# A change to a kernel

A Trainium2 kernel in Tile for eight cores. Each change is traced through the code before it is run; then its result is given, and at the end why.

## The inputs

From the reference program:

~~~python
D_MODEL = 1024
BATCH = 1
SEQ = 1024
DEPTH = 2
N_A = DEPTH // 2
N_B = DEPTH - N_A
LRU_WIDTH = D_MODEL
LRU_HEADS = 8
LRU_BLOCK = LRU_WIDTH // LRU_HEADS
LRU_CONV = 4
LRU_C = 8.0
N_HEADS = 8
HEAD_DIM = D_MODEL // N_HEADS
Q_BLOCK = 128
D_FF = 3 * D_MODEL
FFN_CONV = 3
DN_ALPHA = (2 * DEPTH) ** 0.25
DN_BETA = (8 * DEPTH) ** -0.25
LN_EPS = 1e-5
kernel_name = "yoco_rglru_stickbreak_convffn_deepnorm"
_drawn_inputs = setup_float32
def setup_float32(seed: int = 0) -> dict:
    key = jax.random.key(0)
    ks = jax.random.split(key, 24)
    f32 = jnp.float32
    def nrm(k, shape, fan_in, gain=1.0):
        return jax.random.normal(k, shape, f32) * (gain * fan_in ** -0.5)
    def small(k, shape):
        return 0.01 * jax.random.normal(k, shape, f32)
    W, HD = LRU_WIDTH, N_HEADS * HEAD_DIM
    u = jax.random.uniform(ks[8], (N_A, W), f32, minval=0.9, maxval=0.999)
    s = u ** (1.0 / LRU_C)
    lru_a_param = jnp.log(s) - jnp.log1p(-s)
    kv_w = jnp.concatenate([nrm(ks[11], (D_MODEL, HD), D_MODEL),
                            nrm(ks[12], (D_MODEL, HD), D_MODEL, DN_BETA)], axis=1)
    return {
        "x": jax.random.normal(ks[0], (BATCH, SEQ, D_MODEL), f32),
        "lru_w_in": nrm(ks[1], (N_A, D_MODEL, 2 * W), D_MODEL),
        "lru_b_in": small(ks[2], (N_A, 2 * W)),
        "lru_conv_w": nrm(ks[3], (N_A, LRU_CONV, W), LRU_CONV),
        "lru_conv_b": small(ks[4], (N_A, W)),
        "lru_w_gates": nrm(ks[5], (N_A, LRU_HEADS, LRU_BLOCK, 2 * LRU_BLOCK), LRU_BLOCK),
        "lru_b_gates": small(ks[6], (N_A, LRU_HEADS, 2 * LRU_BLOCK)),
        "lru_a_param": lru_a_param,
        "lru_w_out": nrm(ks[9], (N_A, W, D_MODEL), W, DN_BETA),
        "lru_b_out": small(ks[10], (N_A, D_MODEL)),
        "kv_w": kv_w,
        "attn_w_q": nrm(ks[13], (N_B, D_MODEL, HD), D_MODEL),
        "attn_w_out": nrm(ks[14], (N_B, HD, D_MODEL), HD, DN_BETA),
        "ffn_w_up": nrm(ks[15], (DEPTH, D_MODEL, 2 * D_FF), D_MODEL),
        "ffn_conv_w": nrm(ks[16], (DEPTH, FFN_CONV, 2 * D_FF), FFN_CONV),
        "ffn_conv_b": small(ks[17], (DEPTH, 2 * D_FF)),
        "ffn_w_down": nrm(ks[18], (DEPTH, D_FF, D_MODEL), D_FF, DN_BETA),
        "ln_g": 1.0 + small(ks[19], (DEPTH, 2, D_MODEL)),
        "ln_b": small(ks[20], (DEPTH, 2, D_MODEL)),
    }
def setup_float32(seed=0):
    import zlib
    import numpy as np
    out = dict(_drawn_inputs(seed))
    spreads = {}
    factors = {'lru_b_in': 4.072,
     'lru_conv_b': 4.596,
     'lru_b_gates': 62.106,
     'lru_b_out': 7.919,
     'ffn_conv_b': 8.0,
     'ln_g': 2.688,
     'ln_b': 2.768}
    for name, (base, spread) in spreads.items():
        noise = np.random.default_rng([zlib.crc32(name.encode()), seed]).standard_normal(out[name].shape)
        drawn = base * np.exp(spread * noise) if base else spread * noise
        out[name] = __import__('jax').numpy.asarray(drawn.astype(out[name].dtype))
    for name, factor in factors.items():
        out[name] = (out[name] * factor).astype(out[name].dtype)
    return out
def setup_inputs():
    return {k: jnp.asarray(v).astype(jnp.bfloat16) for k, v in setup_float32(0).items()}
~~~

## The kernel

This version passes the check below. Lines that stand in the diff are not repeated here, as marked.

~~~python
from concourse import mybir
import concourse.bass as bass
from concourse.masks import make_identity
A = mybir.ActivationFunctionType
O = mybir.AluOpType
# ... lines 6 to 11 stand in the diff
NH = 2
HT = 512
ON = 64
SCALE = 128 ** -0.5
def input_shard_spec():
    c = ("core_a", "core_b", "hbm")
    return {
        "lru_conv_w": (None, None, c),
        "lru_conv_b": (None, c),
        "lru_w_gates": (None, c, None, None),
        "lru_b_gates": (None, c, None),
        "lru_a_param": (None, c),
        "attn_w_q": (None, None, c),
    }
def kernel(tc, ins, outs):
    nc = tc.nc
    out = outs[0][0]
    x = ins["x"][0]
    V, S, T, P, SY = nc.vector, nc.scalar, nc.tensor, nc.gpsimd, nc.sync
    import contextlib
    with contextlib.ExitStack() as es:
        cp = es.enter_context(tc.sbuf_pool(name="const", bufs=1))
        wp = es.enter_context(tc.sbuf_pool(name="wts", bufs=1))
        ap = es.enter_context(tc.sbuf_pool(name="act", bufs=1))
        tp = es.enter_context(tc.sbuf_pool(name="tmp", bufs=2))
        ps = es.enter_context(tc.psum_pool(name="ps", bufs=1))
        pid = SY.partition_id()
        def psum(tag, bufs, shape, dt=F32):
# ... lines 40 to 47 stand in the diff
        def load_x(b):
# ... lines 49 to 73 stand in the diff
        for h in range(NH):
            SY.dma_start(out=xo_r[h * 64:(h + 1) * 64, :], in_=x[bass.ds(pid * 64 + h * 512, 64), :])
        SY.dma_start(out=stg2[0:6], in_=ins["ffn_conv_w"].rearrange("l k (h n) -> (l k) h n", h=2)[:, :, bass.ds(pid * 384, 384)])
        SY.dma_start(out=stg2[6:8], in_=ins["ffn_conv_b"].rearrange("l (h n) -> l h n", h=2)[:, :, bass.ds(pid * 384, 384)])
        flight = []
        DEP = mybir.DependencyInfo(mybir.DependencyClass.Sync, mybir.DependencyReason.DATA)
        def wload(dst, src, depth=2):
            d = SY.dma_start(out=dst, in_=src)
            if len(flight) >= depth:
                tc.add_manual_dep(d.ins, flight[-depth].ins.name, DEP, reason="load pacing")
            flight.append(d)
        def load_k(dst, src, step):
            n = dst.shape[1]
            for a in range(0, n, step):
                wload(dst[:, a:a + step], src[:, a:a + step])
        w_out = wp.tile([128, 8, 1024], BF, name="w_out", tag="w_1k")
        load_k(w_out, ins["lru_w_out"][0].rearrange("(a p) n -> p a n", p=128), 2)
        w_up, w_dn = [None, None], [None, None]
        def load_up(l):
            t = wp.tile([128, 8, 2, 384], BF, name=f"w_up{l}", tag="w_up")
            v = ins["ffn_w_up"][l].rearrange("(a p) (h n) -> p a h n", p=128, h=2)
            for a in range(0, 8, 4):
                for h in range(2):
                    wload(t[:, a:a + 4, h, :], v[:, a:a + 4, h, bass.ds(pid * 384, 384)])
            w_up[l] = t
        def load_dn(l):
            t = wp.tile([128, 24, 1024], BF, name=f"w_dn{l}", tag="w_dn", bufs=1)
            load_k(t, ins["ffn_w_down"][l].rearrange("(a p) n -> p a n", p=128), 2)
            w_dn[l] = t
        load_up(0)
        load_dn(0)
        w_q = wp.tile([128, 8, 128], BF, name="w_q")
        wload(w_q[:], ins["attn_w_q"][0].rearrange("(a p) n -> p a n", p=128))
        w_kv = wp.tile([128, 8, 2, 128], BF, name="w_kv", tag="w_in")
        kv_v = ins["kv_w"].rearrange("(a p) (h n) -> p a h n", p=128, h=2)
        for h in range(2):
            wload(w_kv[:, :, h, :], kv_v[:, :, h, bass.ds(pid * 128, 128)])
        w_o = wp.tile([128, 8, 1024], BF, name="w_o", tag="w_1k")
        load_k(w_o, ins["attn_w_out"][0].rearrange("(a p) n -> p a n", p=128), 2)
        load_up(1)
        ones = cp.tile([128, 128], BF, name="ones")
        P.memset(ones[:], 1.0 / 1024)
        maskneg = cp.tile([128, 128], BF, name="maskneg")
        P.memset(maskneg[:], 0.0)
        P.affine_select(out=maskneg[:], in_=maskneg[:], pattern=[[-1, 128]], compare_op=O.is_gt,
# ... lines 119 to 267 stand in the diff
            return par2[:, hh * 3 + j, l * 3 + k:l * 3 + k + 1]
        def cb(l, hh, j):
# ... lines 270 to 436 stand in the diff
~~~

## The check

Each version is built for the chip and then run in the instruction-level simulator with its race detector on. The run must end, and the outputs must be finite and agree with the reference within bounds. A version can fail by a data race, a semaphore race, a deadlock, NaN or inf, wrong values, a read of memory that it has not written, or a refusal by the build. The simulator fills memory that was never written with NaN and refuses most reads of bytes that still belong to an earlier tile. Tile gives a tile its slot at its first write; tiles of one tag take their slots in the order in which the code first writes them, while other ready work may be reordered; a deadlock over slots is found when the kernel is built.

## Change 1, to the kernel above

~~~diff
--- before.py
+++ after.py
@@ -6,6 +6,7 @@
 BF = mybir.dt.bfloat16
 F32 = mybir.dt.float32
 I32 = mybir.dt.int32
+E = mybir.EngineType
 GROUPS = [list(range(8))]
 ALPHA = 4 ** 0.25
 EPS = 1e-5
@@ -40,8 +41,16 @@
             return ps.tile(shape, dt, name=tag, tag=tag, bufs=bufs)
         def mmt():
             return psum("mm", 4, [128, 512])
+        def tps():
+            return psum("tp", 2, [128, 8, 128], BF)
+        es.enter_context(tc.manual_schedule(engines={E.PE, E.Activation, E.DVE, E.Pool}))
         warm = cp.tile([128, 512], BF, name="warm")
         V.memset(warm[:], 0.5)
+        def keep_warm(n):
+            if n:
+                pw = mmt()
+                for _ in range(n):
+                    T.matmul(pw[:], lhsT=warm[:, 0:128], rhs=warm[:], start=True, stop=True)
         ident = cp.tile([128, 128], BF, name="ident")
         make_identity(nc, ident[:])
         xr = []
@@ -49,25 +58,25 @@
             t = ap.tile([128, 1024], BF, name=f"xr{b}", tag="xr", bufs=6)
             SY.dma_start(out=t[:], in_=x[b * 128:(b + 1) * 128, :])
             xr.append(t)
+        stgA = cp.tile([10, 128], BF, name="stgA")
+        stgB = cp.tile([72, 128], BF, name="stgB")
+        stg2 = cp.tile([8, 2, 384], BF, name="stg2")
+        S.dma_start(out=stgA[2:6, :], in_=ins["lru_conv_w"][0])
+        S.dma_start(out=stgA[6:7, :], in_=ins["lru_conv_b"][:, :])
+        S.dma_start(out=stgA[7:9, :], in_=ins["lru_b_gates"][0, 0].rearrange("(h n) -> h n", h=2))
+        S.dma_start(out=stgA[9:10, :], in_=ins["lru_a_param"][:, :])
+        SY.dma_start(out=stgA[0:2, :], in_=ins["lru_b_in"][0].rearrange("(h n) -> h n", h=2)[:, bass.ds(pid * 128, 128)])
         for b in range(4):
             load_x(b)
         w_in = wp.tile([128, 8, 2, 128], BF, name="w_in", tag="w_in")
         win_v = ins["lru_w_in"][0].rearrange("(a p) (h n) -> p a h n", p=128, h=2)
         for h in (1, 0):
             SY.dma_start(out=w_in[:, :, h, :], in_=win_v[:, :, h, bass.ds(pid * 128, 128)])
-        stg1 = cp.tile([128, 128], BF, name="stg1")
-        stg2 = cp.tile([8, 2, 384], BF, name="stg2")
-        P.memset(stg1[:], 0.0)
-        SY.dma_start(out=stg1[0:2, :], in_=ins["lru_b_in"][0].rearrange("(h n) -> h n", h=2)[:, bass.ds(pid * 128, 128)])
-        P.dma_start(out=stg1[2:6, :], in_=ins["lru_conv_w"][0])
-        P.dma_start(out=stg1[6:7, :], in_=ins["lru_conv_b"][:, :])
-        P.dma_start(out=stg1[7:9, :], in_=ins["lru_b_gates"][0, 0].rearrange("(h n) -> h n", h=2))
-        P.dma_start(out=stg1[9:10, :], in_=ins["lru_a_param"][:, :])
         wg = wp.tile([128, 256], BF, name="wg")
         P.dma_start(out=wg[:], in_=ins["lru_w_gates"][0, 0])
-        P.dma_start(out=stg1[10:18, :], in_=ins["lru_b_out"][0].rearrange("(a n) -> a n", a=8))
-        P.dma_start(out=stg1[18:50, :], in_=ins["ln_g"].rearrange("l i (a n) -> (l i a) n", a=8))
-        P.dma_start(out=stg1[50:82, :], in_=ins["ln_b"].rearrange("l i (a n) -> (l i a) n", a=8))
+        P.dma_start(out=stgB[0:8, :], in_=ins["lru_b_out"][0].rearrange("(a n) -> a n", a=8))
+        P.dma_start(out=stgB[8:40, :], in_=ins["ln_g"].rearrange("l i (a n) -> (l i a) n", a=8))
+        P.dma_start(out=stgB[40:72, :], in_=ins["ln_b"].rearrange("l i (a n) -> (l i a) n", a=8))
         for b in range(4, 8):
             load_x(b)
         xo_r = ap.tile([128, 1024], BF, name="xo_r", tag="xr", bufs=6)
@@ -119,149 +128,167 @@
                         fill=-1e30, base=0, channel_multiplier=1)
         zeros = cp.tile([128, 1], F32, name="zeros")
         P.memset(zeros[:], 0.0)
-        def tps():
-            return psum("tp", 1, [128, 8, 128], BF)
-        pw = mmt()
-        for _ in range(10):
-            T.matmul(pw[:], lhsT=warm[:, 0:128], rhs=warm[:], start=True, stop=True)
-        xT = [ap.tile([128, 8, HT], BF, name=f"xT{h}", tag=f"xgB{h}") for h in range(NH)]
-        def transpose_x(b):
-            pt = tps()
-            for a in range(8):
-                T.transpose(pt[:, a], xr[b][:, a * 128:(a + 1) * 128], ident[:])
-            dst = xT[b // 4][:, :, (b % 4) * 128:(b % 4) * 128 + 128]
-            V.tensor_copy(out=dst[:, 0:4], in_=pt[:, 0:4])
-            S.copy(out=dst[:, 4:8], in_=pt[:, 4:8])
-        for b in range(4):
-            transpose_x(b)
-        par = cp.tile([128, 96], F32, name="par")
-        par2 = cp.tile([128, 6, 8], F32, name="par2")
-        pt = tps()
-        T.transpose(pt[:, 0], stg1[:], ident[:])
-        V.tensor_copy(out=par[:], in_=pt[:, 0, 0:96])
-        B_Y, B_X, CW, CB, BGI, BGR, APM, BO, LG, LB = 0, 1, 2, 6, 7, 8, 9, 10, 18, 50
-        def col(i, n=1):
-            return par[:, i:i + n]
-        der = cp.tile([128, 8], F32, name="der")
-        S.activation(out=der[:, 2:3], in_=col(APM), func=A.Softplus, scale=-1.0)
-        V.tensor_scalar(out=der[:, 0:1], in0=der[:, 2:3], scalar1=-8.0, scalar2=None, op0=O.mult)
-        V.tensor_scalar(out=der[:, 1:2], in0=der[:, 2:3], scalar1=-4.0, scalar2=None, op0=O.mult)
-        V.tensor_scalar(out=der[:, 3:5], in0=par[:, BGI:BGI + 2], scalar1=0.5, scalar2=None, op0=O.mult)
-        V.scalar_tensor_tensor(out=der[:, 5:6], in0=col(B_X), scalar=col(CW + 3), in1=col(CB), op0=O.mult, op1=O.add)
-        xb = tp.tile([128, 4 + 1024], F32, name="xb", tag="pb")
-        P.memset(xb[:, 0:4], 0.0)
-        hs = tp.tile([128, 1024], F32, name="hs", tag="m_a")
-        lru_src = [ap.tile([128, 8, ON], BF, name=f"lru_src{h}", tag=f"f_src{h}0") for h in range(NH)]
+        xb = ap.tile([128, 3 + 1024], BF, name="xb")
+        P.memset(xb[:, 0:3], 0.0)
         comm = {}
         def open_comm(bufs, n):
             cm = tc.collective(replica_groups=GROUPS, shared_outs=[b[:] for b in bufs], sems=n)
             comm["cm"], comm["cc"], comm["i"] = cm, cm.__enter__(), 0
         def close_comm():
             comm["cm"].__exit__(None, None, None)
-        def alltoall(dst, src, **kw):
+        def exchange(dst, src, **kw):
             cc = comm["cc"]
             sem = cc.sems[comm["i"]]
             comm["i"] += 1
             n = cc.remote_dma_broadcast_einops(dst, src, remote_sem=sem, **kw)
             cc.wait_inc(sem, n, acquire=[dst])
-        lru = {}
-        def lru_in(h):
-            px = mmt()
-            py = mmt()
+        xT = [ap.tile([128, 8, HT], BF, name=f"xT{h}", tag=f"xgB{h}") for h in range(NH)]
+        def transpose_x(b, split):
+            pt = tps()
+            for a in range(8):
+                T.transpose(pt[:, a], xr[b][:, a * 128:(a + 1) * 128], ident[:])
+            dst = xT[b // 4][:, :, (b % 4) * 128:(b % 4) * 128 + 128]
+            V.tensor_copy(out=dst[:, 0:4], in_=pt[:, 0:4])
+            if split:
+                S.copy(out=dst[:, 4:8], in_=pt[:, 4:8])
+            else:
+                V.tensor_copy(out=dst[:, 4:8], in_=pt[:, 4:8])
+        parA = cp.tile([128, 10], F32, name="parA")
+        parB = cp.tile([128, 72], F32, name="parB")
+        par2 = cp.tile([128, 6, 8], F32, name="par2")
+        B_Y, B_X, CW, CB, BGI, BGR, APM = 0, 1, 2, 6, 7, 8, 9
+        LG, LB = 8, 40
+        def col(i, n=1):
+            return parA[:, i:i + n]
+        der = cp.tile([128, 8], F32, name="der")
+        dg = cp.tile([128, 4, 128], BF, name="dg")
+        def params_a():
+            pt = tps()
+            T.transpose(pt[:, 0, 0:10], stgA[:], ident[0:10, 0:10])
+            V.tensor_copy(out=parA[:], in_=pt[:, 0, 0:10])
+            S.activation(out=der[:, 2:3], in_=col(APM), func=A.Softplus, scale=-1.0)
+            V.tensor_scalar(out=der[:, 3:5], in0=parA[:, BGI:BGI + 2], scalar1=0.5, scalar2=None, op0=O.mult)
+            for k in range(4):
+                V.tensor_scalar(out=dg[:, k], in0=ident[:], scalar1=col(CW + k), scalar2=None, op0=O.mult)
+            V.tensor_scalar(out=der[:, 1:2], in0=der[:, 2:3], scalar1=-4.0, scalar2=None, op0=O.mult)
+        def params_b():
+            pt = tps()
+            T.transpose(pt[:, 0, 0:72], stgB[:], ident[0:72, 0:72])
+            V.tensor_copy(out=parB[:], in_=pt[:, 0, 0:72])
+            V.tensor_scalar(out=parB[:, LG:LG + 32], in0=parB[:, LG:LG + 32], scalar1=0.375, scalar2=None, op0=O.mult)
+            pt = tps()
+            for i in range(6):
+                T.transpose(pt[:, 0, i * 8:i * 8 + 8], stg2[:, i // 3, (i % 3) * 128:(i % 3) * 128 + 128], ident[0:8, 0:8])
+            V.tensor_copy(out=par2[:].rearrange("p a b -> p (a b)"), in_=pt[:, 0, 0:48])
+        hs = tp.tile([128, 1024], F32, name="hs", tag="m_a", bufs=3)
+        lru_src = [ap.tile([128, 8, ON], BF, name=f"lru_src{h}", tag=f"f_src{h}0") for h in range(NH)]
+        L = [{}, {}]
+        def lru_p(h, hh):
+            p = mmt()
             for k in range(8):
-                T.matmul(px[:], lhsT=w_in[:, k, 1], rhs=xT[h][:, k], start=(k == 0), stop=(k == 7))
-            for k in range(8):
-                T.matmul(py[:], lhsT=w_in[:, k, 0], rhs=xT[h][:, k], start=(k == 0), stop=(k == 7))
-            o = 4 + h * HT
-            S.activation(out=xb[:, o:o + HT], in_=px[:], func=A.Identity, bias=col(B_X))
-            acc = tp.tile([128, HT], F32, name="acc_l", tag="acc", bufs=5)
-            S.activation(out=acc[:], in_=px[:], func=A.Identity, bias=der[:, 5:6], scale=col(CW + 3))
-            for k in range(3):
-                xc = tp.tile([128, HT], BF, name="xc", tag="ob", bufs=5) if k == 2 else None
-                V.scalar_tensor_tensor(out=(xc if k == 2 else acc)[:], in0=xb[:, o - 3 + k:o - 3 + k + HT],
-                                       scalar=col(CW + k), in1=acc[:], op0=O.mult, op1=O.add)
-            yg = tp.tile([128, HT], BF, name="yg", tag="ob", bufs=5)
-            S.activation(out=yg[:], in_=py[:], func=A.Gelu_apprx_tanh, bias=col(B_Y))
-            gi, gr = mmt(), mmt()
-            T.matmul(gr[:], lhsT=wg[:, 128:256], rhs=xc[:], start=True, stop=True)
-            T.matmul(gi[:], lhsT=wg[:, 0:128], rhs=xc[:], start=True, stop=True)
+                T.matmul(p[:], lhsT=w_in[:, k, hh], rhs=xT[h][:, k], start=(k == 0), stop=(k == 7))
+            L[h]["yx"[hh]] = p
+        def lru_xb(h):
+            S.activation(out=xb[:, 3 + h * HT:3 + (h + 1) * HT], in_=L[h]["x"][:], func=A.Identity, bias=col(B_X))
+        def lru_conv(h):
+            p = mmt()
+            for k in range(4):
+                T.matmul(p[:], lhsT=dg[:, k], rhs=xb[:, h * HT + k:h * HT + k + HT], start=(k == 0), stop=(k == 3))
+            xc = tp.tile([128, HT], BF, name="xc", tag="ob", bufs=5)
+            S.activation(out=xc[:], in_=p[:], func=A.Identity, bias=col(CB))
+            L[h]["xc"] = xc
+        def lru_gates(h):
+            gr, gi = mmt(), mmt()
+            T.matmul(gr[:], lhsT=wg[:, 128:256], rhs=L[h]["xc"][:], start=True, stop=True)
+            T.matmul(gi[:], lhsT=wg[:, 0:128], rhs=L[h]["xc"][:], start=True, stop=True)
+            L[h]["gr"], L[h]["gi"] = gr, gi
+        def lru_act1(h):
             tr = tp.tile([128, HT], F32, name="tr", tag="acc", bufs=5)
-            S.activation(out=tr[:], in_=gr[:], func=A.Tanh, bias=der[:, 4:5], scale=0.5)
+            S.activation(out=tr[:], in_=L[h]["gr"][:], func=A.Tanh, bias=der[:, 4:5], scale=0.5)
+            av = tp.tile([128, HT], F32, name="av", tag="acc", bufs=5)
+            S.activation(out=av[:], in_=tr[:], func=A.Exp, bias=der[:, 1:2], scale=der[:, 1:2])
             ti = tp.tile([128, HT], F32, name="ti", tag="acc", bufs=5)
-            S.activation(out=ti[:], in_=gi[:], func=A.Tanh, bias=der[:, 3:4], scale=0.5)
-            av = tp.tile([128, HT], F32, name="av", tag="acc", bufs=5)
-            a2 = tp.tile([128, HT], F32, name="a2", tag="acc", bufs=5)
-            S.activation(out=a2[:], in_=tr[:], func=A.Exp, bias=der[:, 0:1], scale=der[:, 0:1])
-            S.activation(out=av[:], in_=tr[:], func=A.Exp, bias=der[:, 1:2], scale=der[:, 1:2])
-            S.activation(out=a2[:], in_=a2[:], func=A.Relu, bias=1.0, scale=-1.0)
+            S.activation(out=ti[:], in_=L[h]["gi"][:], func=A.Tanh, bias=der[:, 3:4], scale=0.5)
+            V.scalar_tensor_tensor(out=tr[:], in0=av[:], scalar=-1.0, in1=av[:], op0=O.mult, op1=O.mult)
+            V.tensor_scalar(out=tr[:], in0=tr[:], scalar1=1.0, scalar2=0.0, op0=O.add, op1=O.max)
+            gx = tp.tile([128, HT], F32, name="gx", tag="wt")
+            V.scalar_tensor_tensor(out=gx[:], in0=ti[:], scalar=1.0, in1=L[h]["xc"][:], op0=O.add, op1=O.mult)
+            L[h].update(a2=tr, av=av, gx=gx)
+        def lru_act2(h):
+            a2, gx = L[h]["a2"], L[h]["gx"]
             S.activation(out=a2[:], in_=a2[:], func=A.Sqrt, scale=0.25)
             if h == 0:
                 V.memset(a2[:, 0:1], 0.5)
-            gx = tp.tile([128, HT], F32, name="gx", tag="wt")
-            V.scalar_tensor_tensor(out=gx[:], in0=ti[:], scalar=1.0, in1=xc[:], op0=O.add, op1=O.mult)
+            yg = tp.tile([128, HT], BF, name="yg", tag="ob", bufs=5)
+            S.activation(out=yg[:], in_=L[h]["y"][:], func=A.Gelu_apprx_tanh, bias=col(B_Y))
             V.tensor_tensor(out=gx[:], in0=gx[:], in1=a2[:], op=O.mult)
             hv = hs[:, h * HT:(h + 1) * HT]
-            V.tensor_tensor_scan(out=hv, data0=av[:], data1=gx[:],
+            V.tensor_tensor_scan(out=hv, data0=L[h]["av"][:], data1=gx[:],
                                  initial=(0.0 if h == 0 else hs[:, HT - 1:HT]), op0=O.mult, op1=O.add)
             V.tensor_tensor(out=lru_src[h][:].rearrange("p a b -> p (a b)"), in0=hv, in1=yg[:], op=O.mult)
-            alltoall(lru_dst[h][:], lru_src[h][:], rearrange="R p S f -> S p R f")
-        def new_state(name):
-            return ap.tile([128, 8, ON], F32, name=name, tag="xres", bufs=4)
+            exchange(lru_dst[h][:], lru_src[h][:], rearrange="R p S f -> S p R f")
         MAGIC = 0x5F3759DF
-        def layernorm(pm, xres, idx, nm, slot=lambda a: a):
-            yb = tp.tile([128, 8, ON], BF, name="yb")
-            V.tensor_tensor(out=yb[:], in0=pm[:], in1=xres[:], op=O.add)
-            sq = tp.tile([128, 8, ON], BF, name="sq")
-            V.tensor_tensor(out=sq[:], in0=yb[:], in1=yb[:], op=O.mult)
-            st = psum("st", 1, [128, 2, ON])
-            for a in range(8):
-                T.matmul(st[:, 0], lhsT=ones[:], rhs=yb[:, a], start=(a == 0), stop=(a == 7))
-            for a in range(8):
-                T.matmul(st[:, 1], lhsT=ones[:], rhs=sq[:, a], start=(a == 0), stop=(a == 7))
-            m2 = tp.tile([128, ON], F32, name="m2")
-            S.activation(out=m2[:], in_=st[:, 0], func=A.Square)
-            xc = tp.tile([128, 8, ON], F32, name="xcen")
-            V.tensor_tensor(out=xc[:], in0=yb[:], in1=st[:, 0].unsqueeze(1).to_broadcast([128, 8, ON]), op=O.subtract)
-            vv = tp.tile([128, ON], F32, name="vv")
-            V.scalar_tensor_tensor(out=vv[:], in0=st[:, 1], scalar=EPS, in1=m2[:], op0=O.add, op1=O.subtract)
-            V.tensor_scalar(out=vv[:], in0=vv[:], scalar1=EPS, scalar2=None, op0=O.max)
-            r0 = tp.tile([128, ON], I32, name="r0")
-            V.tensor_scalar(out=r0[:], in0=vv[:].bitcast(I32), scalar1=-0.5, scalar2=float(MAGIC), op0=O.mult, op1=O.add)
-            rs = r0[:].bitcast(F32)
-            q = tp.tile([128, ON], F32, name="q")
-            for it in range(2):
-                V.tensor_tensor(out=q[:], in0=rs, in1=rs, op=O.mult)
-                V.scalar_tensor_tensor(out=q[:], in0=q[:], scalar=-0.5, in1=vv[:], op0=O.mult, op1=O.mult)
-                rn = tp.tile([128, ON], F32, name="rn", bufs=3)
-                V.scalar_tensor_tensor(out=rn[:], in0=q[:], scalar=1.5, in1=rs, op0=O.add, op1=O.mult)
-                rs = rn[:]
-            V.tensor_tensor(out=xc[:], in0=xc[:], in1=rs.unsqueeze(1).to_broadcast([128, 8, ON]), op=O.mult)
-            xn = ap.tile([128, 8, ON], BF, name=nm, tag="xn", bufs=4)
-            for a in range(8):
-                g, b = col(LG + idx * 8 + a), col(LB + idx * 8 + a)
-                if a % 2:
-                    S.activation(out=xn[:, slot(a)], in_=xc[:, a], func=A.Identity, bias=b, scale=g)
-                else:
-                    V.tensor_scalar(out=xn[:, slot(a)], in0=xc[:, a], scalar1=g, scalar2=b, op0=O.mult, op1=O.add)
-            return xn
+        class Norm:
+            def __init__(self, pm, res, idx, nm, slot=lambda a: a):
+                self.pm, self.res, self.idx, self.nm, self.slot = pm, res, idx, nm, slot
+            def sums(self):
+                self.yb = tp.tile([128, 8, ON], BF, name="yb")
+                self.sq = tp.tile([128, 8, ON], BF, name="sq")
+                yb, sq = self.yb, self.sq
+                for g in range(2):
+                    r = slice(g * 4, g * 4 + 4)
+                    V.scalar_tensor_tensor(out=yb[:, r], in0=self.res[:, r], scalar=ALPHA, in1=self.pm[:, r], op0=O.mult, op1=O.add)
+                S.activation(out=sq[:, 0:4], in_=yb[:, 0:4], func=A.Square)
+                V.tensor_tensor(out=sq[:, 4:8], in0=yb[:, 4:8], in1=yb[:, 4:8], op=O.mult)
+            def stats(self):
+                self.st = psum("tp", 2, [128, 8, ON])
+                for i, t in ((0, self.yb), (1, self.sq)):
+                    for a in range(8):
+                        T.matmul(self.st[:, i], lhsT=ones[:], rhs=t[:, a], start=(a == 0), stop=(a == 7))
+            def apply(self):
+                st, yb, idx = self.st, self.yb, self.idx
+                m2 = tp.tile([128, ON], F32, name="m2")
+                S.activation(out=m2[:], in_=st[:, 0], func=A.Square)
+                xc = tp.tile([128, 8, ON], F32, name="xcen")
+                V.tensor_tensor(out=xc[:], in0=yb[:], in1=st[:, 0].unsqueeze(1).to_broadcast([128, 8, ON]), op=O.subtract)
+                vv = tp.tile([128, ON], F32, name="vv")
+                V.scalar_tensor_tensor(out=vv[:], in0=st[:, 1], scalar=EPS, in1=m2[:], op0=O.add, op1=O.subtract)
+                V.tensor_scalar(out=vv[:], in0=vv[:], scalar1=EPS, scalar2=None, op0=O.max)
+                r0 = tp.tile([128, ON], I32, name="r0")
+                V.tensor_scalar(out=r0[:], in0=vv[:].bitcast(I32), scalar1=-0.5, scalar2=float(MAGIC), op0=O.mult, op1=O.add)
+                rs = r0[:].bitcast(F32)
+                t = tp.tile([128, ON], F32, name="t")
+                V.tensor_tensor(out=t[:], in0=rs, in1=rs, op=O.mult)
+                V.tensor_tensor(out=t[:], in0=t[:], in1=vv[:], op=O.mult)
+                V.scalar_tensor_tensor(out=t[:], in0=t[:], scalar=-10.0 / 3, in1=t[:], op0=O.add, op1=O.mult)
+                V.scalar_tensor_tensor(out=t[:], in0=t[:], scalar=5.0, in1=rs, op0=O.add, op1=O.mult)
+                V.tensor_tensor(out=xc[:], in0=xc[:], in1=t[:].unsqueeze(1).to_broadcast([128, 8, ON]), op=O.mult)
+                xn = ap.tile([128, 8, ON], BF, name=f"xn{self.nm}", tag="xn", bufs=4)
+                for a in (0, 5, 1, 6, 2, 7, 3, 4):
+                    g, b = parB[:, LG + idx * 8 + a:LG + idx * 8 + a + 1], parB[:, LB + idx * 8 + a:LB + idx * 8 + a + 1]
+                    if a > 4:
+                        S.activation(out=xn[:, self.slot(a)], in_=xc[:, a], func=A.Identity, bias=b, scale=g)
+                    else:
+                        V.tensor_scalar(out=xn[:, self.slot(a)], in0=xc[:, a], scalar1=g, scalar2=b, op0=O.mult, op1=O.add)
+                self.xn = xn
+                return xn
         gdst = [None, None]
         def new_gdst(nm, ab):
             for h in range(NH):
                 gdst[h] = ap.tile([128, 8, 8, ON], BF, name=f"{nm}{h}", tag=f"xg{ab}{h}")
             return list(gdst)
-        def gather(xn, nm, h):
-            xg = gdst[h]
-            alltoall(xg[:], xn[:], repeat="R p a f -> S p a R f")
-            return xg
-        def residual(xn, nm, bias=None):
-            r = new_state(nm)
-            P.tensor_scalar(out=r[:], in0=xn[:], scalar1=ALPHA, scalar2=None, op0=O.mult)
-            return r
-        def proj_out(w, src, nk):
+        def gather(ln, h):
+            xn = ln.apply()
+            exchange(gdst[h][:], xn[:], repeat="R p a f -> S p a R f")
+            return xn
+        def proj_out(w, src, nk, bias=None):
             pm = psum("acc", 2, [128, 8, ON])
             for a in range(8):
                 for k in range(nk):
-                    T.matmul(pm[:, a], lhsT=w[:, k, a * 128:(a + 1) * 128], rhs=src(k), start=(k == 0), stop=(k == nk - 1))
+                    T.matmul(pm[:, a], lhsT=w[:, k, a * 128:(a + 1) * 128], rhs=src(k), start=(k == 0),
+                             stop=(k == nk - 1 and bias is None))
+                if bias is not None:
+                    T.matmul(pm[:, a], lhsT=bias, rhs=ident[0:72, a:a + 1].to_broadcast([72, ON]), start=False, stop=True)
             return pm
         ffn_h = {}
         def cw(l, k, hh, j):
@@ -270,167 +297,290 @@
             return par2[:, hh * 3 + j, 6 + l:7 + l]
         def f_bufs(l):
             return [[ap.tile([128, 8, ON], BF, name=f"f_dst{l}{h}{j}", tag=f"f_dst{h}{j}") for j in range(3)] for h in range(NH)]
-        def ffn_up(l, h, xg, fdst, js):
-            for j in js:
+        class Up:
+            def __init__(self, l, h, j, xg, fdst):
+                self.a = (l, h, j, xg, fdst)
+                self.pu, self.ob = [None, None], [None, None]
+            def mm(self, hh):
+                l, h, j, xg, fdst = self.a
+                pu = mmt()
+                for k in range(8):
+                    T.matmul(pu[:], lhsT=w_up[l][:, k, hh, j * 128:(j + 1) * 128], rhs=xg[:, k], start=(k == 0), stop=(k == 7))
+                self.pu[hh] = pu
+            def conv(self, hh):
+                l, h, j, xg, fdst = self.a
+                pu = self.pu[hh]
+                acc = tp.tile([128, HT], F32, name="acc_f", tag="acc", bufs=5)
+                S.activation(out=acc[:], in_=pu[:], func=A.Identity, bias=cb(l, hh, j), scale=cw(l, 2, hh, j))
+                if h == 0:
+                    hist = ap.tile([128, 2], F32, name=f"hist{l}{hh}{j}")
+                    S.copy(out=hist[:], in_=pu[:, HT - 2:HT])
+                    ffn_h[l, hh, j] = hist
+                else:
+                    hist = ffn_h[l, hh, j]
+                    for c, k, f in ((0, 1, 1), (0, 0, 0), (1, 0, 1)):
+                        S.activation(out=acc[:, c:c + 1], in_=hist[:, f:f + 1], func=A.Identity, scale=cw(l, k, hh, j), bias=acc[:, c:c + 1])
+                ob = tp.tile([128, HT], BF, name="ob", bufs=5)
+                V.scalar_tensor_tensor(out=acc[:, 1:HT], in0=pu[:, 0:HT - 1], scalar=cw(l, 1, hh, j), in1=acc[:, 1:HT], op0=O.mult, op1=O.add)
+                V.scalar_tensor_tensor(out=ob[:, 2:HT], in0=pu[:, 0:HT - 2], scalar=cw(l, 0, hh, j), in1=acc[:, 2:HT], op0=O.mult, op1=O.add)
+                S.copy(out=ob[:, 0:2], in_=acc[:, 0:2])
+                self.ob[hh] = ob
+            def post(self):
+                l, h, j, xg, fdst = self.a
                 src = ap.tile([128, 8, ON], BF, name=f"f_src{l}{h}{j}", tag=f"f_src{h}{j}")
-                res = []
-                for hh in range(2):
-                    pu = mmt()
-                    for k in range(8):
-                        T.matmul(pu[:], lhsT=w_up[l][:, k, hh, j * 128:(j + 1) * 128],
-                                 rhs=xg[:, k], start=(k == 0), stop=(k == 7))
-                    acc = tp.tile([128, HT], F32, name="acc_f", tag="acc", bufs=5)
-                    S.activation(out=acc[:], in_=pu[:], func=A.Identity, bias=cb(l, hh, j), scale=cw(l, 2, hh, j))
-                    if h == 0:
-                        hist = ap.tile([128, 2], F32, name=f"hist{l}{hh}{j}")
-                        V.tensor_copy(out=hist[:], in_=pu[:, HT - 2:HT])
-                        ffn_h[l, hh, j] = hist
-                    else:
-                        hist = ffn_h[l, hh, j]
-                        V.scalar_tensor_tensor(out=acc[:, 0:1], in0=hist[:, 1:2], scalar=cw(l, 1, hh, j), in1=acc[:, 0:1], op0=O.mult, op1=O.add)
-                        V.scalar_tensor_tensor(out=acc[:, 0:2], in0=hist[:, 0:2], scalar=cw(l, 0, hh, j), in1=acc[:, 0:2], op0=O.mult, op1=O.add)
-                    V.scalar_tensor_tensor(out=acc[:, 1:HT], in0=pu[:, 0:HT - 1], scalar=cw(l, 1, hh, j), in1=acc[:, 1:HT], op0=O.mult, op1=O.add)
-                    ob = tp.tile([128, HT], BF, name="ob", bufs=5)
-                    P.tensor_copy(out=ob[:, 0:2], in_=acc[:, 0:2])
-                    V.scalar_tensor_tensor(out=ob[:, 2:HT], in0=pu[:, 0:HT - 2], scalar=cw(l, 0, hh, j), in1=acc[:, 2:HT], op0=O.mult, op1=O.add)
-                    res.append(ob)
                 ge = tp.tile([128, HT], BF, name="ge")
-                S.activation(out=ge[:], in_=res[0][:], func=A.Gelu_apprx_tanh)
-                V.tensor_tensor(out=src[:].rearrange("p a b -> p (a b)"), in0=ge[:], in1=res[1][:], op=O.mult)
-                alltoall(fdst[h][j][:], src[:], rearrange="R p S f -> S p R f")
-        def ffn_down(l, dst):
-            pm = psum("acc", 2, [128, 8, ON])
-            for js in ((0, 1), (2,)):
-                for a in range(8):
-                    for j in js:
-                        for R in range(8):
-                            T.matmul(pm[:, a], lhsT=w_dn[l][:, R * 3 + j, a * 128:(a + 1) * 128], rhs=dst[j][:, R],
-                                     start=(a == 0 and j == 0 and R == 0), stop=(j == 2 and R == 7), skip_group_check=True)
+                S.activation(out=ge[:], in_=self.ob[0][:], func=A.Gelu_apprx_tanh)
+                V.tensor_tensor(out=src[:].rearrange("p a b -> p (a b)"), in0=ge[:], in1=self.ob[1][:], op=O.mult)
+                exchange(fdst[h][j][:], src[:], rearrange="R p S f -> S p R f")
+            def all(self):
+                self.mm(0)
+                self.conv(0)
+                self.mm(1)
+                self.conv(1)
+                self.post()
+        def down(l, dst, js, pm=None):
+            first = pm is None
+            if first:
+                pm = psum("acc", 2, [128, 8, ON])
+            for a in range(8):
+                for j in js:
+                    for R in range(8):
+                        T.matmul(pm[:, a], lhsT=w_dn[l][:, R * 3 + j, a * 128:(a + 1) * 128], rhs=dst[j][:, R],
+                                 start=(first and a == 0 and j == 0 and R == 0), stop=(j == 2 and R == 7), skip_group_check=True)
             return pm
         QTT = ap.tile([128, 2, HT], BF, name="QTT", tag="xr", bufs=6)
         QT = [QTT[:, h] for h in range(NH)]
         KT = ap.tile([128, 1024], BF, name="KT", tag="xr", bufs=6)
         VV = ap.tile([128, 8, 128], BF, name="VV", tag="xr", bufs=6)
-        def qkv(h, xg):
+        def att_k(h, xg):
             pk = mmt()
             for k in range(8):
                 T.matmul(pk[:], lhsT=w_kv[:, k, 0], rhs=xg[:, k], start=(k == 0), stop=(k == 7))
             S.copy(out=KT[:, h * HT:(h + 1) * HT], in_=pk[:])
+        def att_q(h, xg):
             pq = mmt()
             for k in range(8):
                 T.matmul(pq[:], lhsT=w_q[:, k], rhs=xg[:, k], start=(k == 0), stop=(k == 7))
             S.copy(out=QT[h], in_=pq[:])
+        def att_v(h, xg):
             pv = mmt()
             for t in range(4):
                 for k in range(8):
                     T.matmul(pv[:, t * 128:(t + 1) * 128], lhsT=xg[:, k, 2 * t:2 * t + 2, :], rhs=w_kv[:, k, 1],
                              start=(k == 0), stop=(k == 7))
-            V.tensor_copy(out=VV[:, h * 4:h * 4 + 4].rearrange("p a b -> p (a b)"), in_=pv[:])
-        def attn(h):
-            po = psum("acc", 2, [128, 8, ON])
+            S.copy(out=VV[:, h * 4:h * 4 + 4].rearrange("p a b -> p (a b)"), in_=pv[:])
+        att = {}
+        def att_z(i):
+            h, qi = i // 4, i % 4
+            kv = (i + 1) * 128
+            qT = QT[h][:, qi * 128:(qi + 1) * 128]
+            m = tp.tile([128, 1024], F32, name="m_a", tag="m_a", bufs=3)
+            for c0 in reversed(range(0, kv, 512)):
+                c1 = min(c0 + 512, kv)
+                pz = mmt()
+                if c1 == kv:
+                    d0 = kv - 128
+                    T.matmul(pz[:, d0 - c0:c1 - c0], lhsT=ident[:], rhs=maskneg[:], start=True, stop=False)
+                    T.matmul(pz[:, d0 - c0:c1 - c0], lhsT=qT, rhs=KT[:, d0:c1], start=False, stop=True)
+                    if d0 > c0:
+                        T.matmul(pz[:, 0:d0 - c0], lhsT=qT, rhs=KT[:, c0:d0], start=True, stop=True)
+                else:
+                    T.matmul(pz[:], lhsT=qT, rhs=KT[:, c0:c1], start=True, stop=True)
+                S.activation(out=m[:, c0:c1], in_=pz[:, 0:c1 - c0], func=A.Sigmoid, scale=-SCALE)
+            att[i] = m
+        def att_w(i):
+            kv = (i + 1) * 128
+            m = att[i]
+            pb = tp.tile([128, 1032], F32, name="pb", tag="pb")
+            V.memset(pb[:, kv:kv + 1], 1.0)
+            V.tensor_tensor_scan(out=pb[:, 0:kv][:, ::-1], data0=m[:, 0:kv][:, ::-1], data1=zeros[:, 0:1].to_broadcast([128, kv]),
+                                 initial=1.0, op0=O.mult, op1=O.add)
+            wt = tp.tile([128, 1024], BF, name="wt", tag="wt")
+            V.tensor_tensor(out=wt[:, 0:kv], in0=pb[:, 1:kv + 1], in1=pb[:, 0:kv], op=O.subtract)
+            att[i] = wt
+        def att_t(i):
+            pt = tps()
+            for t in range(i + 1):
+                T.transpose(pt[:, t], att[i][:, t * 128:(t + 1) * 128], ident[:])
+            wT = tp.tile([128, 8, 128], BF, name="wT")
+            S.copy(out=wT[:, 0:i + 1], in_=pt[:, 0:i + 1])
+            att[i] = wT
+        def att_o(i, po):
+            qi = i % 4
             pof = po[:].rearrange("p a b -> p (a b)")
-            for qi in range(4):
-                i = h * 4 + qi
-                kv = (i + 1) * 128
-                qT = QT[h][:, qi * 128:(qi + 1) * 128]
-                m = tp.tile([128, 1024], F32, name="m_a", tag="m_a")
-                cuts = list(range(0, kv, 512))
-                for c0 in reversed(cuts):
-                    c1 = min(c0 + 512, kv)
-                    pz = mmt()
-                    if c1 == kv:
-                        d0 = kv - 128
-                        T.matmul(pz[:, d0 - c0:c1 - c0], lhsT=ident[:], rhs=maskneg[:], start=True, stop=False)
-                        T.matmul(pz[:, d0 - c0:c1 - c0], lhsT=qT, rhs=KT[:, d0:c1], start=False, stop=True)
-                        if d0 > c0:
-                            T.matmul(pz[:, 0:d0 - c0], lhsT=qT, rhs=KT[:, c0:d0], start=True, stop=True)
-                    else:
-                        T.matmul(pz[:], lhsT=qT, rhs=KT[:, c0:c1], start=True, stop=True)
-                    S.activation(out=m[:, c0:c1], in_=pz[:, 0:c1 - c0], func=A.Sigmoid, scale=-SCALE)
-                pb = tp.tile([128, 1032], F32, name="pb", tag="pb")
-                V.memset(pb[:, kv:kv + 1], 1.0)
-                V.tensor_tensor_scan(out=pb[:, 0:kv][:, ::-1], data0=m[:, 0:kv][:, ::-1], data1=zeros[:, 0:1].to_broadcast([128, kv]),
-                                     initial=1.0, op0=O.mult, op1=O.add)
-                wt = tp.tile([128, 1024], BF, name="wt", tag="wt")
-                V.tensor_tensor(out=wt[:, 0:kv], in0=pb[:, 1:kv + 1], in1=pb[:, 0:kv], op=O.subtract)
-                pt = tps()
-                for t in range(i + 1):
-                    T.transpose(pt[:, t], wt[:, t * 128:(t + 1) * 128], ident[:])
-                wT = tp.tile([128, 8, 128], BF, name="wT")
-                S.copy(out=wT[:, 0:i + 1], in_=pt[:, 0:i + 1])
-                for t in range(i + 1):
-                    T.matmul(pof[:, qi * 128:(qi + 1) * 128], lhsT=VV[:, t], rhs=wT[:, t], start=(t == 0), stop=(t == i))
+            for t in range(i + 1):
+                T.matmul(pof[:, qi * 128:(qi + 1) * 128], lhsT=VV[:, t], rhs=att[i][:, t], start=(t == 0), stop=(t == i))
+        def att_send(h, po):
             src = ap.tile([128, 8, ON], BF, name=f"at_src{h}", tag=f"f_src{h}1")
-            dst = at_dst[h]
-            V.tensor_copy(out=src[:], in_=po[:])
-            alltoall(dst[:], src[:], rearrange="R p S f -> S p R f")
+            S.copy(out=src[:], in_=po[:])
+            exchange(at_dst[h][:], src[:], rearrange="R p S f -> S p R f")
         lru_dst = [ap.tile([128, 8, ON], BF, name=f"lru_dst{h}", tag=f"f_dst{h}0") for h in range(NH)]
-        open_comm(lru_dst + new_gdst("xa", "A"), 4)
-        lru_in(0)
-        for b in range(4, 8):
-            transpose_x(b)
-        lru_in(1)
+        xa = new_gdst("xa", "A")
+        open_comm(lru_dst + xa, 4)
+        keep_warm(8)
+        for b in range(4):
+            transpose_x(b, True)
+            keep_warm(1)
+        params_a()
+        keep_warm(2)
+        lru_p(0, 1)
+        lru_xb(0)
+        transpose_x(4, False)
+        transpose_x(5, False)
+        lru_conv(0)
+        transpose_x(6, False)
+        transpose_x(7, False)
+        lru_gates(0)
+        lru_act1(0)
+        lru_p(0, 0)
+        lru_p(1, 1)
+        lru_xb(1)
+        lru_act2(0)
+        lru_conv(1)
+        lru_gates(1)
+        lru_act1(1)
+        lru_p(1, 0)
         pt = tps()
         for a in range(8):
             T.transpose(pt[:, a], xo_r[:, a * 128:(a + 1) * 128], ident[:])
-        xres = [new_state(f"xres0{h}") for h in range(NH)]
-        for h in range(NH):
-            V.tensor_scalar(out=xres[h][:], in0=pt[:, :, h * 64:(h + 1) * 64], scalar1=ALPHA, scalar2=None, op0=O.mult)
-            for a in range(8):
-                P.tensor_scalar(out=xres[h][:, a], in0=xres[h][:, a], scalar1=col(BO + a), scalar2=None, op0=O.add)
-        pt = tps()
-        for i in range(6):
-            T.transpose(pt[:, 0, i * 8:i * 8 + 8], stg2[:, i // 3, (i % 3) * 128:(i % 3) * 128 + 128], ident[0:8, 0:8])
-        V.tensor_copy(out=par2[:].rearrange("p a b -> p (a b)"), in_=pt[:, 0, 0:48])
-        def out_ln_gather(h, pm, idx, nm):
-            xn = layernorm(pm, xres[h], idx, f"xn{nm}{h}")
-            xg = gather(xn, nm, h)
-            xres[h] = residual(xn, f"xres{nm}{h}")
-            return xg
-        def ffn(l, xg, fdst, after):
-            ffn_up(l, 0, xg[0], fdst, (0, 1, 2))
-            ffn_up(l, 1, xg[1], fdst, (0, 1))
-            after(0, ffn_down(l, fdst[0]))
-            ffn_up(l, 1, xg[1], fdst, (2,))
-            after(1, ffn_down(l, fdst[1]))
-        xg = [None, None]
-        for h in range(NH):
-            pm = proj_out(w_out, lambda k: lru_dst[h][:, k, :], 8)
-            xg[h] = out_ln_gather(h, pm, 0, "xa")
+        xoT = ap.tile([128, 8, 128], BF, name="xoT")
+        V.tensor_copy(out=xoT[:], in_=pt[:])
+        params_b()
+        res = [xoT[:, :, h * 64:(h + 1) * 64] for h in range(NH)]
+        pm = proj_out(w_out, lambda k: lru_dst[0][:, k, :], 8, bias=stgB[:])
+        n0 = Norm(pm, res[0], 0, "xa0")
+        n0.sums()
+        keep_warm(2)
+        n0.stats()
+        lru_act2(1)
+        res[0] = gather(n0, 0)
+        keep_warm(6)
+        pm = proj_out(w_out, lambda k: lru_dst[1][:, k, :], 8, bias=stgB[:])
+        n1 = Norm(pm, res[1], 0, "xa1")
+        n1.sums()
+        def ffn(l, xg, fdst, norm, between, tail, sent=None):
+            Up(l, 0, 0, xg[0], fdst).all()
+            if between:
+                between(l, xg, fdst)
+            else:
+                Up(l, 0, 1, xg[0], fdst).all()
+            Up(l, 0, 2, xg[0], fdst).all()
+            Up(l, 1, 0, xg[1], fdst).all()
+            a = norm(0, down(l, fdst[0], (0, 1, 2)))
+            a.sums()
+            u = Up(l, 1, 1, xg[1], fdst)
+            u.mm(0)
+            a.stats()
+            u.mm(1)
+            tail(0, a)
+            u.conv(0)
+            u.conv(1)
+            u.post()
+            Up(l, 1, 2, xg[1], fdst).all()
+            if sent:
+                sent()
+            pm = down(l, fdst[1], (0, 1))
+            down(l, fdst[1], (2,), pm)
+            b = norm(1, pm)
+            b.sums()
+            return b
+        keep_warm(2)
+        n1.stats()
+        res[1] = gather(n1, 1)
         close_comm()
         fdst = f_bufs(0)
-        open_comm(fdst[0] + fdst[1] + new_gdst("xb", "B"), 8)
-        xg2 = [None, None]
-        def after0(h, pm):
-            xg2[h] = out_ln_gather(h, pm, 1, "xb")
-        ffn(0, xg, fdst, after0)
+        xb_g = new_gdst("xb", "B")
+        open_comm(fdst[0] + fdst[1] + xb_g, 8)
+        def norm1(h, pm):
+            return Norm(pm, res[h], 1, f"xb{h}")
+        def tail1(h, n):
+            res[h] = gather(n, h)
+        n1 = ffn(0, xa, fdst, norm1, None, tail1)
+        att_k(0, xb_g[0])
+        n1.stats()
+        tail1(1, n1)
         close_comm()
         load_dn(1)
-        at_dst = [ap.tile([128, 8, ON], BF, name=f"at_dst{h}", tag=f"f_dst{h}1") for h in range(NH)]
-        open_comm(at_dst + new_gdst("xc", "A"), 4)
-        qkv(0, xg2[0])
-        attn(0)
-        qkv(1, xg2[1])
+        at_dst = [ap.tile([128, 8, ON], BF, name=f"at_dst{h}") for h in range(NH)]
+        xc_g = new_gdst("xc", "A")
+        fdst = f_bufs(1)
+        open_comm(at_dst + xc_g + fdst[0] + fdst[1], 10)
+        att_q(0, xb_g[0])
+        for i in range(4):
+            att_z(i)
+            att_w(i)
+        att_v(0, xb_g[0])
+        po = psum("acc", 2, [128, 8, ON])
+        att_t(0)
+        att_t(1)
+        att_o(0, po)
+        att_t(2)
+        att_o(1, po)
+        att_t(3)
+        att_o(2, po)
+        att_o(3, po)
+        att_send(0, po)
+        att_k(1, xb_g[1])
+        att_q(1, xb_g[1])
+        att_z(4)
+        att_w(4)
+        att_z(5)
         pm = proj_out(w_o, lambda k: at_dst[0][:, k, :], 8)
-        xg[0] = out_ln_gather(0, pm, 2, "xc")
-        attn(1)
-        pm = proj_out(w_o, lambda k: at_dst[1][:, k, :], 8)
-        xg[1] = out_ln_gather(1, pm, 2, "xc")
-        close_comm()
-        fdst = f_bufs(1)
+        n0 = Norm(pm, res[0], 2, "xc0")
+        n0.sums()
+        att_z(6)
+        n0.stats()
+        att_w(5)
+        res[0] = gather(n0, 0)
+        att_v(1, xb_g[1])
+        po = psum("acc", 2, [128, 8, ON])
+        att_t(4)
+        att_z(7)
+        att_w(6)
+        att_t(5)
+        att_o(4, po)
+        att_w(7)
+        att_o(5, po)
+        att_t(6)
+        att_o(6, po)
+        att_t(7)
+        att_o(7, po)
+        att_send(1, po)
+        def between(l, xg, fd):
+            u = Up(l, 0, 1, xg[0], fd)
+            pm = proj_out(w_o, lambda k: at_dst[1][:, k, :], 8)
+            n = Norm(pm, res[1], 2, "xc1")
+            n.sums()
+            u.mm(0)
+            n.stats()
+            u.mm(1)
+            res[1] = gather(n, 1)
+            u.conv(0)
+            u.conv(1)
+            u.post()
         fin = [ap.tile([128, 8, 512], BF, name=f"fin{h}", tag=f"xgB{h}") for h in range(NH)]
-        open_comm(fdst[0] + fdst[1] + fin, 8)
-        def after1(h, pm):
-            xn = layernorm(pm, xres[h], 3, f"xnd{h}", slot=lambda a: (a % 4) * 2 + a // 4)
-            pt = psum("tp", 1, [128, 8, 128], BF)
+        def norm2(h, pm):
+            return Norm(pm, res[h], 3, f"xd{h}", slot=lambda a: (a % 4) * 2 + a // 4)
+        fr = [None, None]
+        def tail2(h, n):
+            xn = n.apply()
+            pt = tps()
             xv = xn[:].rearrange("p (v u) f -> p v (u f)", u=2)
             for v in range(4):
                 T.transpose(pt[:, v], xv[:, v], ident[:])
-            fr = tp.tile([128, 512], BF, name="fr", tag="ob", bufs=5)
-            V.tensor_copy(out=fr[:], in_=pt[:, 0:4].rearrange("p a b -> p (a b)"))
-            alltoall(fin[h][:], fr[:], repeat="R p c -> S p R c")
+            fr[h] = ap.tile([128, 512], BF, name=f"fr{h}")
+            V.tensor_copy(out=fr[h][:], in_=pt[:, 0:4].rearrange("p a b -> p (a b)"))
+        def send_out(h):
+            exchange(fin[h][:], fr[h][:], repeat="R p c -> S p R c")
             for u in range(2):
                 SY.dma_start(out=out[h * HT:(h + 1) * HT, u * 512:(u + 1) * 512].rearrange("(s f) c -> f s c", s=8),
                              in_=fin[h][u * 64:(u + 1) * 64])
-        ffn(1, xg, fdst, after1)
+        def last_exchange():
+            close_comm()
+            open_comm(fin, 2)
+            send_out(0)
+        n1 = ffn(1, xc_g, fdst, norm2, between, tail2, last_exchange)
+        n1.stats()
+        tail2(1, n1)
+        send_out(1)
         close_comm()
~~~

### Trace

1. Hunks in order.
- Hunk 1: alias `E`.
- Hunk 2: `tps()` moves up, tag "tp" goes from 1 to 2 PSUM slots; `tc.manual_schedule` on PE, ACT, DVE, Pool; `keep_warm` writes "mm" tiles.
- Hunk 3: `stg1` and its memset give way to `stgA` [10,128] and `stgB` [72,128]; four loads move from Pool to ACT.
- Hunk 4: `xb` becomes bf16 [128,1027] in `ap`; `parA`, `parB`, `dg`; the LRU is split into stages with the conv on PE; "m_a" gets 3 slots; `Norm` puts `st` in "tp"; `proj_out` gains a bias matmul; `xres` goes.
- Hunk 5: `Up`, `down`, `att_*`; new issue order; `at_dst`, `fr`, `xoT` get their own tags; the collective scopes are regrouped.

2. PSUM banks. "mm" 4, "acc" 2, "tp" 2. `[128,8,128]` bf16 is 2048 B and `[128,8,ON]` fp32 is 2048 B, one bank each. Tag "st" is gone. The sum is 8, the bank count in the Trainium skill, "PSUM — Partial Sum Buffer". It fits.

3. SBUF. Added per partition: "m_a" +4096, `xb` about 2060, `xoT` 2048, `at_dst` 2048, `fr` 2048, `dg` 1024, about 13.3 KiB. Removed: "xres" 8192, `q`/`rn` net 768. Net growth is near 4.5 KiB, and the total cannot be formed from the printed lines.

4. Staging coverage. `stgA` rows 0:2, 2:6, 6:7, 7:9, 9:10 are all loaded. `stgB` rows 0:8, 8:40, 40:72 likewise. The transposes read 10 and 72 rows, and the copies read `pt[:,0,0:10]` and `0:72`, both even counts. Losing the memset exposes nothing. `der` column 0 is no longer written, and its only reader `a2` is gone.

5. Conv on PE. `xb` column 3+t holds token t, and columns 0:3 are zero. Tap k reads column h·512+k+t, token t+k−3, times `CW+k` on the diagonal of `dg[:,k]`. For h=1, k=3 the slice ends at 1027, the tile's width. `lru_xb(1)` precedes `lru_conv(1)`. `tr = max(1 − av², 0)` equals the old Relu form, since `a2` was exp(−8s(tr+1)) = av².

6. "mm" slots in the LRU, 4 slots. x0 is freed by `lru_xb(0)`, conv0 by its activation, gr0 and gi0 by `lru_act1(0)`. y0 lives until `lru_act2(0)`, beside x1 only. After that come conv1, gr1, gi1 and y1. y1 is held until `lru_act2(1)`, across `keep_warm(2)`, which leaves three other slots. If slots rotate strictly, y1's successor is the fourth later tile, well after `lru_act2(1)`. No cycle.

7. "xr" slots, 6. Write order: xr0..xr7, `xo_r`, then KT, QTT, VV. xr6, xr7 and `xo_r` need xr0..2, freed by the first transposes. KT and the rest come long after all are read. Closed.

8. "w_in" slot. `w_kv` waits for `lru_p(1,0)`, and the paced SP chain ahead of it holds only loads. `w_o` waits for the last `proj_out(w_out)`. `load_up(1)` waits for the last up projection of FFN 0. `load_dn(1)` follows it. Do the remote DMAs share the SP queue with these blocked loads? SP is outside the manual set, and ready work may be reordered there. The engine of `remote_dma_broadcast_einops` is not printed.

9. Bias matmul. `lhsT=stgB` is K=72, M=128, and `rhs=ident[0:72,a]` is broadcast to 64 columns. The result is `stgB[a,m]` = b_out[a·128+m], for a<8. It accumulates at once after group a, with the bits of those columns set. Both operands start at partition 0 and are bf16 SBUF. The zero step lies on a free dim. The printed lines show no breach.

10. Newton step. With u = v·r², `(t − 10/3)·t` gives u² − 10u/3, and `(t+5)·rs` follows. Times 0.375 this is r(15/8 − 5u/4 + 3u²/8), the third-order step. The 0.375 is folded into `parB[:,8:40]`, exactly ln_g. A seed error of about 3.5% leaves roughly 1e-4. `res` is now bf16 times `ALPHA`, the same values as before, except that the first no longer holds b_out, which the bias matmul adds.

11. "xn" slots, 4. `xn` now serves as residual. Order: xa0, xa1, xb0, xb1, xc0, and so on. xc0 needs xa0's slot, last read in `a.sums()` of FFN 0. At most three are live. "yb" and "sq" (2 slots): n0 is applied before `n1.sums()`. Closed.

12. "tp" with `st`. Each `st` is released by its `apply`, which follows before two more "tp" tiles appear. In attention: st(xc0), `gather`, then `att_t(4)`. In `tail2`, `st` and `pt` take one slot each.

13. Attention slots. "m_a" (3): m4, m5, m6 are allocated with `att_w(4)` done, m7 after `att_w(5)`. "pb" (2) is freed within `att_w`. "wt" has 2 slots, no `bufs` given, in a pool with `bufs=2`. Second half: w4, w5, then `att_t(4)` before `att_w(6)`, `att_t(5)` before `att_w(7)`. That holds. First half: `for i in range(4): att_z(i); att_w(i)` writes wt0..wt3 before `att_t(0)`.

14. Does the first half close a cycle? wt2's write on DVE needs wt0's slot, released by the transposes of `att_t(0)` on PE. Ahead of those on PE stand z0..z3 and `att_v`. z3's `pz` slot is freed by ACT sigmoids. Sigmoid 3 writes m3, needing m0's slot, freed by scan 0, early on DVE. `att_v`'s `pv` needs a "mm" slot: pq, z0, z1, z2, z3, pv, so z0's or z1's, freed by a sigmoid. None of this waits on wt2. PE reaches `att_t(0)`, DVE proceeds, and `att_t(1)` frees wt1 for wt3. At run time no cycle of engines exists. The code order, however, puts the releasing reader after the blocked write. Slots are given at first write and other ready work may pass, so the build can resolve it. How `manual_schedule` treats this is not printed.

15. "wT" (2). `att_t(2)` follows `att_o(0)`, `att_t(3)` follows `att_o(1)`. Second half: t4, t5, o4, o5, t6, o6, t7. The `start=True` at each `qi` clears bits only, and earlier column blocks are complete.

16. "acc" PSUM (2). po0, pm(xc0), po1, pm(xc1), and the downs: each is released before the second successor. The split `down(..., (0,1))`, `(2,)` uses one `start` on the bank, so later columns overwrite on cleared bits and then add.

17. Collective counts. Scope 1: 2+2 = 4. Scope 2: 6+2 = 8. Scope 3: at 2, xc 2, fdst 6 = 10, closed in `sent()` after the sixth `post`. Scope 4: 2. All match `sems`.

18. Remote writes into reused slots. `xb_g` shares xgB with `xT`, read out before scope 2. `xc_g` shares xgA with `xa`, last read in FFN 0. fdst(1) follows `down(0,…)` and `close_comm()`. `fin0` shares with `xb_g[0]`, which `att_k` reads before scope 3 and `att_q`/`att_v` inside it, all before scope 4 opens. `at_dst` got its own tag because it now coexists with fdst(1). Sources "f_src": `at_src1` shares with `f_src111`, written later.

19. `Up.conv`. For h=1 the three ACT updates give col0 += w1·hist1 + w0·hist0 and col1 += w0·hist1, matching the old lines. `S.copy(ob[:,0:2])` follows the DVE update of col 1 by data dependency. ACT and DVE reads of `pu` in one bank are serialised by the framework. "ob" (5) and "acc" (5): the LRU holds tr, av, ti per half, and ti0 is freed early, so five suffice.

20. Weighing. Arithmetic, coverage, bank and semaphore counts agree. The riskiest places are the four `wt` tiles on two slots under a fixed order (a possible deadlock at the build), closed by `att_t(0)` depending on nothing behind wt2, and an SBUF total that cannot be summed. No fault is certain, so a pass is the forecast, with moderate confidence.

Verdict before the run: it passes the check (chance of passing: 57 in 100).

### Result

The version was refused by the build.

~~~text
ValueError: Not enough space for pool "tmp" with 55.0625 kb per partition, max_allocated=0 in MemoryType.SB. There was 51.59375 kb per partition left
Pool allocated at kernel.py:42
~~~

## Trying a fix

The message gives pool "tmp" a need of 55.0625 kb against 51.59375 kb left: 3.46875 kb, or 3552 bytes, too much. The printed tiles give exactly that need: "m_a" 12288, "acc" 10240, "pb" 8256, "ob" 5120, "wt", "wT" and "xcen" 4096 each, "yb", "sq" and "ge" 2048 each, "m2", "vv", "r0" and "t" 512 each, in all 56384 bytes. The change's `bufs=3` on `hs` and `m` adds 4096. A repair must free 3552. Dropping that slot suffices alone. Two slots serve the order: `hs` ends in `lru_act2(1)`; m6 takes m4's slot after `att_w(4)`, m7 takes m5's after `att_w(5)`. Moving `xoT` alone would free only 2048.

~~~diff
--- before.py
+++ after.py
@@ -181,5 +181,5 @@
                 T.transpose(pt[:, 0, i * 8:i * 8 + 8], stg2[:, i // 3, (i % 3) * 128:(i % 3) * 128 + 128], ident[0:8, 0:8])
             V.tensor_copy(out=par2[:].rearrange("p a b -> p (a b)"), in_=pt[:, 0, 0:48])
-        hs = tp.tile([128, 1024], F32, name="hs", tag="m_a", bufs=3)
+        hs = tp.tile([128, 1024], F32, name="hs", tag="m_a")
         lru_src = [ap.tile([128, 8, ON], BF, name=f"lru_src{h}", tag=f"f_src{h}0") for h in range(NH)]
         L = [{}, {}]
@@ -375,5 +375,5 @@
             kv = (i + 1) * 128
             qT = QT[h][:, qi * 128:(qi + 1) * 128]
-            m = tp.tile([128, 1024], F32, name="m_a", tag="m_a", bufs=3)
+            m = tp.tile([128, 1024], F32, name="m_a", tag="m_a")
             for c0 in reversed(range(0, kv, 512)):
                 c1 = min(c0 + 512, kv)
~~~

"tmp" falls to 52288 bytes, 51.0625 kb, which leaves 544 bytes spare. In the first half m2 and m3 need scans 0 and 1, which wait on nothing behind them, so two "m_a" slots close no cycle. The refusal may have hidden later faults: the four `wt` tiles written in code before `att_t(0)` on two slots, and the regrouped collectives with their reused buffers. Those keep the chance moderate. Chance of passing: 66 in 100.

The patched version passed the check.

The pass confirms that giving back 4096 bytes of "tmp" is enough, and that the `wt` tiles and regrouped collectives, which the forecast feared, fail nothing in this check; the patched version was not run on a chip. The patch cures the overflow. It gives up the change's third "m_a" slot: sigmoid 6 now waits for scan 4 and sigmoid 7 for scan 5. Only 544 bytes stay spare.

## Why change 1 failed

What decides is the sum of all four SBUF pools in a partition: "const" 5472, "wts" 84480 and "act" 70048 bytes come first, and "tmp" must fit in the rest of the roughly 208 KiB that the Trainium skill, "SBUF — State Buffer", calls usable. The earlier kernel fitted with 1056 bytes spare, because "m_a" had two slots and `xb`, `fr` and `at_dst` shared the tags "pb", "ob" and "f_dst".

On a chip. The build refuses this version, so no program exists and nothing reaches a chip.

The trace in hindsight. Step 3 went wrong: "Net growth is near 4.5 KiB, and the total cannot be formed from the printed lines." The growth was about right (4608 B), though the listed items add to 13324 B, which is 13.0 KiB and not 13.3, and the `stgB` and `par` changes were skipped. The second half was assumed and is false. Every `cp`, `wp`, `ap` and `tp` tile is printed with shape and dtype, and its tag and `bufs` are printed or follow from its name and its pool. `w_dn` alone is 49152 B. Adding the four pools, with each tile rounded up to 32 B, gives 216384 B, 3392 above 208 KiB, and the same sum for the earlier kernel shows about 1 KiB spare. The message reports 3552 B too much, 160 more than this sum; the printed tiles do not account for those 160 B. The 1056 B above are taken from the message: 4608 less 3552.

Step 20 repeated "an SBUF total that cannot be summed" and ranked the four `wt` tiles on two slots first. The patched version keeps those lines and passes, so they are not a fault in this check.

To carry over. When a change takes tiles out of shared tags or raises `bufs` in a kernel that keeps large weights resident, add up every SBUF pool by tag (largest tile times slots) and compare with about 208 KiB per partition. A net growth of a few KiB says nothing until the headroom of the earlier version is known.
